# A change to a kernel

A Trainium2 kernel in Tile. Each change is traced through the code before it is run; then its result is given, and at the end why.

## The inputs

From the reference program:

~~~python
D_MODEL = 1024
BATCH = 1
SEQ = 2048
DEPTH = 1
HEAD_DIM = 64
D_MIX = D_MODEL
RG_WIDTH = 3 * D_MIX // 8
HG_WIDTH = 3 * D_MIX // 8
SC_WIDTH = D_MIX - RG_WIDTH - HG_WIDTH
RG_HEADS = RG_WIDTH // HEAD_DIM
HG_HEADS = HG_WIDTH // HEAD_DIM
RG_CONV = 4
SC_CONV = 3
FFN_CONV = 3
RG_C = 8.0
HG_CHUNK = 64
D_FF = 2816
PLE_DIM = 256
EPS = 1e-6
PROJ_SIZES = [RG_WIDTH, RG_WIDTH,
              HG_WIDTH, HG_WIDTH, HG_WIDTH, HG_WIDTH,
              SC_WIDTH, SC_WIDTH, SC_WIDTH]
N_PROJ = sum(PROJ_SIZES)
PROJ_SPLITS = [int(s) for s in np.cumsum(PROJ_SIZES)[:-1]]
kernel_name = 'hymba_style_rglru_hgrn2_shortconv_hybrid'
_drawn_inputs = setup_inputs
def setup_inputs(seed: int = 0) -> dict:
    key = jax.random.key(seed)
    ks = jax.random.split(key, 24)
    n = jax.random.normal
    f32 = jnp.float32
    u = jax.random.uniform(ks[10], (DEPTH, RG_WIDTH), f32, 0.9, 0.999)
    a0 = u ** (1.0 / RG_C)
    rg_lambda = jnp.log(a0) - jnp.log1p(-a0)
    return {
        'x': n(ks[0], (BATCH, SEQ, D_MODEL), f32),
        'p': n(ks[1], (DEPTH, BATCH, SEQ, PLE_DIM), f32),
        'norm_mix_gain': 1.0 + 0.02 * n(ks[2], (DEPTH, D_MODEL), f32),
        'w_in': n(ks[3], (DEPTH, D_MODEL, N_PROJ), f32) * D_MODEL ** -0.5,
        'rg_conv_w': n(ks[4], (DEPTH, RG_CONV, RG_WIDTH), f32) * RG_CONV ** -0.5,
        'rg_conv_b': 0.01 * n(ks[5], (DEPTH, RG_WIDTH), f32),
        'rg_w_r': n(ks[6], (DEPTH, RG_HEADS, HEAD_DIM, HEAD_DIM), f32) * HEAD_DIM ** -0.5,
        'rg_b_r': 0.01 * n(ks[7], (DEPTH, RG_HEADS, HEAD_DIM), f32),
        'rg_w_i': n(ks[8], (DEPTH, RG_HEADS, HEAD_DIM, HEAD_DIM), f32) * HEAD_DIM ** -0.5,
        'rg_b_i': 0.01 * n(ks[9], (DEPTH, RG_HEADS, HEAD_DIM), f32),
        'rg_lambda': rg_lambda,
        'hg_lower_bounds': 0.1 * n(ks[11], (DEPTH, HG_WIDTH), f32),
        'sc_conv_w': n(ks[12], (DEPTH, SC_CONV, SC_WIDTH), f32) * SC_CONV ** -0.5,
        'mix_out_gain': 1.0 + 0.02 * n(ks[13], (DEPTH, D_MIX), f32),
        'w_out': n(ks[14], (DEPTH, D_MIX, D_MODEL), f32) * D_MIX ** -0.5,
        'norm_ffn_gain': 1.0 + 0.02 * n(ks[15], (DEPTH, D_MODEL), f32),
        'ffn_w_up': n(ks[16], (DEPTH, D_MODEL, 2 * D_FF), f32) * D_MODEL ** -0.5,
        'ffn_conv_w': n(ks[17], (DEPTH, FFN_CONV, 2 * D_FF), f32) * FFN_CONV ** -0.5,
        'ffn_w_down': n(ks[18], (DEPTH, D_FF, D_MODEL), f32) * D_FF ** -0.5,
        'ple_w_proj': n(ks[19], (DEPTH, PLE_DIM, D_MODEL), f32) * PLE_DIM ** -0.5,
        'ple_w_gate': n(ks[20], (DEPTH, D_MODEL, D_MODEL), f32) * D_MODEL ** -0.5,
        'final_norm_gain': 1.0 + 0.02 * n(ks[21], (D_MODEL,), f32),
    }
def setup_inputs(seed=0):
    import zlib
    import numpy as np
    out = dict(_drawn_inputs(seed))
    spreads = {}
    factors = {'rg_b_r': 23.712,
     'rg_b_i': 8.0,
     'mix_out_gain': 4.031,
     'norm_ffn_gain': 5.063,
     'final_norm_gain': 7.536}
    for name, (base, spread) in spreads.items():
        noise = np.random.default_rng([zlib.crc32(name.encode()), seed]).standard_normal(out[name].shape)
        drawn = base * np.exp(spread * noise) if base else spread * noise
        out[name] = __import__('jax').numpy.asarray(drawn.astype(out[name].dtype))
    for name, factor in factors.items():
        out[name] = (out[name] * factor).astype(out[name].dtype)
    return out
~~~

## The kernel

This version passes the check below.

~~~python
from contextlib import ExitStack
import numpy as np
import concourse.bass as bass
import concourse.tile as tile
from concourse import mybir
from concourse._compat import with_exitstack
F32 = mybir.dt.float32
F32R = mybir.dt.float32r
I32 = mybir.dt.int32
AF = mybir.ActivationFunctionType
ALU = mybir.AluOpType
AX = mybir.AxisListType
P = 128
SEQ = 2048
NH = 2
TH = SEQ // NH
CH = 512
NC = TH // CH
D = 1024
KD = D // P
DFF = 2816
NJ = DFF // P
PLE = 256
NP = PLE // P
EPS = 1e-6
C = 64
NL = 6
KQ = KD // 2
VCOLS = [("g1", 8), ("g2", 8), ("g3", 8), ("gm", 8), ("rcw", 12), ("rcb", 3), ("rbr", 3), ("rbi", 3),
         ("lam", 3), ("hlb", 3), ("scw", 6), ("fcw", 132)]
VOFF = {}
NV = 0
for _n, _w in VCOLS:
    VOFF[_n] = NV
    NV += _w
KIDENT, KONES, KBLK = 0, 128, 129
NK = 257
@with_exitstack
def trunk(ctx, tc, xT, pT, w_in, w_out, w_up, w_down, w_pp, w_pg, wr_bd, wi_bd, vecs, consts, masks, out):
    nc = tc.nc
    cp = ctx.enter_context(tc.tile_pool(name="cp", bufs=1))
    wp = ctx.enter_context(tc.tile_pool(name="wp", bufs=3))
    bp = ctx.enter_context(tc.tile_pool(name="bp", bufs=40))
    dp = ctx.enter_context(tc.tile_pool(name="dp", bufs=1, space=bass.MemoryType.DRAM))
    sp = ctx.enter_context(tc.tile_pool(name="sp", bufs=4))
    mm = ctx.enter_context(tc.tile_pool(name="mm", bufs=2, space=bass.MemoryType.PSUM))
    sm = ctx.enter_context(tc.tile_pool(name="sm", bufs=4, space=bass.MemoryType.PSUM))
    ACT = nc.scalar.activation
    TT = nc.vector.tensor_tensor
    TS = nc.vector.tensor_scalar
    STT = nc.vector.scalar_tensor_tensor
    MUL, ADD, SUB = ALU.mult, ALU.add, ALU.subtract
    MM = nc.tensor.matmul
    uid = [0]
    last_split = [None, None]
    def nm(s):
        uid[0] += 1
        return f"{s}_{uid[0]}"
    def t4(name="t4", dt=F32):
        return bp.tile([P, TH], dt, tag="b", name=nm(name))
    def split_chunk(src, name, eng=None):
        t = t4(name, F32R)
        split(t[:, :CH], t[:, CH:], src, eng)
        return t
    def t2(name="t2"):
        return sp.tile([P, CH], F32, tag="t2", name=nm(name))
    def ps2(name="ps2"):
        return mm.tile([P, TH], F32, tag="mm", name=nm(name))
    def ps1(n=CH, name="ps1"):
        return sm.tile([P, n], F32, tag="sm", name=nm(name))
    def cks(c):
        return slice(c * CH, (c + 1) * CH)
    pools = {}
    def ftile(name, dt=F32):
        return pools["ff"].tile([P, TH], dt, tag="ff", name=nm(name))
    GROUPS = [[j, j + 1] for j in range(0, NJ - 2, 2)] + [[NJ - 2], [NJ - 1]]
    def ple_chunks(last):
        return [(0, CH), (CH, CH // 2), (CH + CH // 2, CH // 2)] if last else [(0, CH), (CH, CH)]
    def kc(w):
        return w.rearrange("p k c -> p (k c)")
    def raw_w(src):
        raw = wp.tile([P, D], F32, tag="wr", name=nm("wr"))
        dst = raw if len(src.shape) == 2 else raw.rearrange("p (a b) -> p a b", b=src.shape[2])
        nc.sync.dma_start(dst, src)
        return raw
    def whole(src, tile_of):
        raw = raw_w(src)
        hi, lo = tile_of("wh", F32R), tile_of("wl", F32R)
        split(hi, lo, raw)
        return hi, lo
    raws = {}
    QS = [slice(0, CH), slice(CH, D)]
    def raw_pair(ab):
        raw = wp.tile([P, D], F32, tag="wr", name=nm("wr"))
        for sl, src in zip(QS, ab):
            nc.sync.dma_start(raw[:, sl], src)
        return raw
    def quarter(j, i, k):
        return kc(w_up[i * NJ + j])[:, QS[k]]
    def raw_q(src):
        raw = pools["ff"].tile([P, CH], F32, tag="q", name=nm("q"), bufs=3)
        dst = raw if len(src.shape) == 2 else raw.rearrange("p (a b) -> p a b", b=src.shape[2])
        nc.sync.dma_start(dst, src)
        return raw
    def one(src):
        t = t4("wt", F32R)
        split(t[:, :CH], t[:, CH:], src)
        return t
    def sums(*key):
        raws[key] = pools["ff"].tile([P, D], F32, tag="s", name=nm("s"), bufs=1)
        return raws[key]
    def up_jobs(hf, j):
        a, b, s = (hf, j, 0), (hf, j, 1), (hf, j, 2)
        def load0():
            raws[a] = raw_pair((quarter(j, 0, 0), quarter(j, 1, 0)))
        def load1():
            raws[b] = raw_pair((quarter(j, 1, 1), quarter(j, 0, 1)))
        def s1():
            t = sums(*s)
            TT(t[:, QS[0]], raws[a][:, QS[1]], raws[b][:, QS[0]], op=ADD)
            TT(t[:, QS[1]], t[:, QS[0]], raws[a][:, QS[0]], op=SUB)
            return one(t[:, QS[0]])
        def s4():
            t = raws[s]
            TT(t[:, QS[0]], raws[b][:, QS[1]], t[:, QS[1]], op=SUB)
            return one(t[:, QS[0]])
        def s3():
            t = raws[s]
            TT(t[:, QS[1]], raws[a][:, QS[0]], raws[a][:, QS[1]], op=SUB)
            return one(t[:, QS[1]])
        if j == 0:
            return [(("f", hf, 0), load0, lambda: one(raws[a][:, QS[0]])),
                    (("f", hf, 1), None, lambda: one(raws[a][:, QS[1]])),
                    (("f", hf, 2), load1, lambda: one(raws[b][:, QS[1]])),
                    (("f", hf, 3), None, lambda: one(raws[b][:, QS[0]]))]
        return [((1, hf, j), load0, lambda: one(raws[a][:, QS[0]])),
                ((5, hf, j), load1, s1),
                ((6, hf, j), None, lambda: one(raws[s][:, QS[1]])),
                ((2, hf, j), None, lambda: one(raws[b][:, QS[1]])),
                ((3, hf, j), None, s4),
                ((7, hf, j), None, s3)]
    def last_job(hf, j):
        def load():
            raws[hf, j, 3] = raw_q(quarter(j, 1, 1))
        return (4, hf, j), load, lambda: one(raws[hf, j, 3])
    def down_jobs(hf, gi):
        js = GROUPS[gi]
        per = 4 // len(js)
        jobs = []
        for i in range(KD // per):
            def load(i=i):
                src = w_down[i * per : (i + 1) * per, :, js[0] : js[-1] + 1, :].rearrange("m p j c -> p m (j c)")
                raws[hf, gi, "d", i] = raw_q(src)
            jobs.append((("d", hf, gi, i), load, lambda i=i: one(raws[hf, gi, "d", i])))
        return jobs
    IN_UNITS = [9, 6, 12, 15, 10, 7, 13, 16, 11, 8, 14, 0, 3, 1, 4, 2, 5, 20, 22, 18, 21, 23, 19, 17]
    wlist = []
    for hf in range(NH):
        wlist += [(("in", hf, m), lambda m=m: whole(kc(w_in[m]), t4)) for m in IN_UNITS]
        wlist += [(("out", hf, c, m), lambda m=m: whole(kc(w_out[m]), t4)) for c in range(NC) for m in range(KD)]
        for j in range(NJ):
            jobs = up_jobs(hf, j)
            if j > 1:
                jobs.insert(2, last_job(hf, j - 1))
            wlist += jobs
            if j % 2 == 0 and j:
                wlist += down_jobs(hf, j // 2 - 1)
        wlist.append(last_job(hf, NJ - 1))
        for gi in range(len(GROUPS) - 2, len(GROUPS)):
            wlist += down_jobs(hf, gi)
        wlist += [(("pg", hf, t, m), lambda m=m: whole(kc(w_pg[m]), t4)) for t in range(len(ple_chunks(hf == NH - 1))) for m in range(KD)]
    wlist = [job if len(job) == 3 else (job[0], None, job[1]) for job in wlist]
    wat = {job[0]: i for i, job in enumerate(wlist)}
    wmade = {}
    wpos = [0, 0]
    def w_upto(n):
        while wpos[1] < min(n, len(wlist)):
            key, _, make = wlist[wpos[1]]
            while wpos[0] <= wpos[1]:
                load = wlist[wpos[0]][1]
                wpos[0] += 1
                if load:
                    load()
            wpos[1] += 1
            wmade[key] = make()
    def w_get(*key, ahead=2, loads=0):
        n = wat[key] + 1 + ahead
        w_upto(n)
        while wpos[0] < min(n + loads, len(wlist)):
            load = wlist[wpos[0]][1]
            wpos[0] += 1
            if load:
                load()
        return wmade.pop(key)
    def w_mlp(*key):
        return w_get(*key, ahead=3, loads=3)
    def split(hi, lo, src, eng=None):
        i = ACT(hi, src, AF.Copy)
        last_split[:] = i, (eng or nc.vector).tensor_tensor(lo, src, hi.bitcast(F32), op=SUB)
    def wsl(w, k):
        return w[0][:, k * P : (k + 1) * P], w[1][:, k * P : (k + 1) * P]
    def mm3(ps, wk, rk, start, stop, **kw):
        MM(ps, wk[0], rk[0], start=start, stop=False, **kw)
        MM(ps, wk[0], rk[1], start=False, stop=False, **kw)
        MM(ps, wk[1], rk[0], start=False, stop=stop, **kw)
    def hsl(t):
        return t[:, :CH], t[:, CH:]
    def proj_gen(ps, w, hs, order=None, k0=0, k1=KD):
        order = order or list(range(KD))
        for i in range(k0, k1):
            k = order[i]
            mm3(ps, wsl(w, k), hsl(hs[k]), i == 0, i == len(order) - 1)
            yield
    def run(g):
        for _ in g:
            pass
    kt = cp.tile([P, KBLK], F32, name="kt")
    ident = kt[:, KIDENT : KIDENT + P]
    onecol = kt[:, KONES : KONES + 1]
    blk = cp.tile([P, P], F32R, name="blk")
    ones = cp.tile([P, P], F32R, name="ones")
    vt = cp.tile([P, NV], F32, name="vt")
    def vec(name, i):
        o = VOFF[name] + i
        return vt[:, o : o + 1]
    epsc = cp.tile([P, 1], F32, name="epsc")
    class Norm:
        def __init__(self):
            self.acc = None
        def add(self, src, eng=None, big=False):
            n = src.shape[-1]
            sq = (t4("sq") if big else t2("sq"))[:, :n]
            ACT(sq, src, AF.Square)
            if self.acc is not None:
                (eng or nc.vector).tensor_tensor(self.acc, self.acc, sq, op=ADD)
            else:
                self.acc = sq
        def rstd(self):
            n = self.acc.shape[-1]
            t = t4("sqs", F32R)
            split(t[:, :n], t[:, CH : CH + n], self.acc)
            pm = ps1(n, "pm")
            MM(pm, ones, t[:, :n], start=True, stop=False)
            MM(pm, ones, t[:, CH : CH + n], start=False, stop=True)
            ACT(self.acc, pm, AF.Ln, bias=epsc)
            ACT(self.acc, self.acc, AF.Exp, scale=-0.5)
        def bcast(self):
            return self.acc
    def head_norm(y, gain, scale=1.0):
        sq = [t2("sqh") for _ in range(NC)]
        parts = []
        for c in range(NC):
            ACT(sq[c], y[:, cks(c)], AF.Square, scale=scale)
            parts.append(split_chunk(sq[c], "sqp"))
        yield
        yield
        for c in range(NC):
            pm = head_sum(parts[c], "pmh")
            ACT(sq[c], pm, AF.Ln, bias=epsc)
        for c in range(NC):
            ACT(sq[c], sq[c], AF.Exp, scale=-0.5)
            STT(y[:, cks(c)], y[:, cks(c)], gain, sq[c], op0=MUL, op1=MUL)
    def head_sum(parts, name):
        ps = ps1(name=name)
        MM(ps, blk, parts[:, :CH], start=True, stop=False)
        MM(ps, blk, parts[:, CH:], start=False, stop=True)
        return ps
    ms = cp.tile([P, 64], F32, name="ms")
    nc.vector.memset(ms, 0.0)
    lam = vt[:, VOFF["lam"] : VOFF["lam"] + 3]
    c_neg, c_y, c_s, c_s2, c_p, nc8, pc8 = (ms[:, 3 * i : 3 * i + 3] for i in range(7))
    lbw, lbs, hlb, hom = (ms[:, 24 + 3 * i : 27 + 3 * i] for i in range(4))
    g8 = ms[:, 40:43]
    def derived():
        TS(c_neg, lam, -1.0, None, op0=MUL)
        TT(c_y, lam, c_neg, op=ALU.min)
        ACT(c_y, c_y, AF.Exp)
        hl = vt[:, VOFF["hlb"] : VOFF["hlb"] + 3]
        TT(lbw, hl, hl, op=SUB)
        ACT(lbw, lbw, AF.Exp)
        nc.vector.reciprocal(lbs, lbw)
        TT(lbw, lbw, lbs, op=MUL)
        TT(hlb, lbw, lbw, op=SUB)
        TS(hom, hlb, -1.0, 1.0, op0=MUL, op1=ADD)
        TS(c_s, c_y, 2.0, None, op0=ADD)
        nc.vector.reciprocal(c_s2, c_s)
        TT(c_s, c_y, c_s2, op=MUL)
        TT(c_s2, c_s, c_s, op=MUL)
        nc.vector.memset(c_p, 1.0 / 17)
        for i in (15, 13, 11, 9, 7, 5, 3, 1):
            TT(c_p, c_p, c_s2, op=MUL)
            TS(c_p, c_p, 1.0 / i, None, op0=ADD)
        TT(c_p, c_p, c_s, op=MUL)
        TS(c_neg, c_neg, 0.0, None, op0=ALU.max)
        STT(c_p, c_p, 2.0, c_neg, op0=MUL, op1=ADD)
        TS(pc8, c_p, 8.0, None, op0=MUL)
        TS(nc8, c_p, -8.0, None, op0=MUL)
        TS(g8, vt[:, VOFF["gm"] + 3 : VOFF["gm"] + 6], 0.125, None, op0=MUL)
    utail = cp.tile([P, 3, 3], F32, name="utail")
    ctail = cp.tile([P, 2, 2], F32, name="ctail")
    ftail = cp.tile([P, 2 * NJ, 2], F32, name="ftail")
    hcar = cp.tile([P, 3], F32, name="hcar")
    scar = cp.tile([P, 3, C], F32, name="scar")
    def conv(dst, src, taps, bias, tail, first, last):
        n = len(taps)
        if bias is None:
            ACT(dst, src, AF.Copy, scale=taps[0])
        else:
            ACT(dst, src, AF.Identity, scale=taps[0], bias=bias)
        for d in range(1, n):
            STT(dst[:, d:TH], src[:, 0 : TH - d], taps[d], dst[:, d:TH], op0=MUL, op1=ADD)
            if not first:
                STT(dst[:, 0:d], tail[:, n - 1 - d : n - 1], taps[d], dst[:, 0:d], op0=MUL, op1=ADD)
        if not last:
            nc.vector.tensor_copy(tail, src[:, TH - n + 1 : TH])
    def h_apply(dst, xs, gain, pr, pool=()):
        for k in range(KD):
            s = t2("hx")
            STT(s, xs[k], vec(gain, k), pr, op0=MUL, op1=MUL)
            dst[k] = split_chunk(s, "h", nc.gpsimd if k in pool else None)
            yield
    def stats_stream(hf, c):
        n = Norm()
        for k in range(KD):
            s = t2("xs")
            nc.gpsimd.dma_start(s, xT[k, :, hf * TH + c * CH : hf * TH + (c + 1) * CH])
            n.add(s)
        n.rstd()
        return n
    nc.vector.memset(epsc, EPS)
    warm = cp.tile([P, 1], F32, name="warm")
    ACT(warm, epsc, AF.Square)
    t = t2("ones")[:, :P]
    nc.vector.memset(t, 1.0 / D)
    ACT(ones, t, AF.Copy)
    h = [[None] * KD for _ in range(NC)]
    x0 = [[], []]
    def x_load(xs, hf, c, eng):
        t0 = hf * TH + c * CH
        for k in range(0, KD, 2):
            t = t4("xl")
            eng.dma_start(t.rearrange("p (k t) -> p k t", k=2), xT[k : k + 2, :, t0 : t0 + CH].rearrange("k p t -> p k t"))
            xs += [t[:, :CH], t[:, CH:]]
    x_load(x0[0], 0, 0, nc.sync)
    nc.sync.dma_start(kt, consts[:, :KBLK])
    w_upto(1)
    nc.sync.dma_start(vt, vecs)
    w_upto(2)
    x_load(x0[1], 0, 1, nc.sync)
    norms = [Norm(), Norm()]
    for k in range(KD):
        norms[0].add(x0[0][k])
    norms[0].rstd()
    pr = norms[0].bcast()
    for k in range(KD):
        norms[1].add(x0[1][k], nc.gpsimd, True)
    run(h_apply(h[0], x0[0], "g1", pr))
    nc.vector.memset(hcar, 0.0)
    nc.vector.memset(scar, 0.0)
    for hf in range(NH):
        first, last = hf == 0, hf == NH - 1
        T0 = hf * TH
        mx = tc.alloc_tile_pool(name=f"mx{hf}", bufs=1)
        accs, qzs = [], []
        for i in range(NC):
            t = mx.tile([P, 8, P], F32, name=nm("acc"))
            nc.gpsimd.memset(t, 0.0)
            accs.append(t)
        for i in range(2):
            t = mx.tile([P, 8, 2, C], F32, name=nm("qz"))
            nc.gpsimd.memset(t, 0.0)
            qzs.append(t)
        y = [None] * KD
        z = {}
        rgw = mx.tile([P, 2, 2, 3, P], F32R, name=nm("rgw"))
        mk = mx.tile([P, NL - 1, C], I32, name=nm("mk"))
        def mixer_consts():
            nc.scalar.dma_start(mk, masks)
            for i, src in enumerate((wr_bd, wi_bd)):
                t = t4("rgw")[:, : 3 * P].rearrange("p (a b) -> p a b", b=P)
                nc.scalar.dma_start(t, src)
                split(rgw[:, i, 0], rgw[:, i, 1], t)
        def hg_f(j, ps):
            f, K = t4("f"), t4("K")
            ACT(f, ps, AF.Sigmoid)
            TS(f, f, hom[:, j : j + 1], hlb[:, j : j + 1], op0=MUL, op1=ADD)
            TS(K, f, -1.0, 1.0, op0=MUL, op1=ADD)
            T = t4("T")
            tl = [f]
            o = 0
            for l in range(NL):
                n = TH >> (l + 1)
                src = tl[-1].rearrange("p (n two) -> p n two", two=2)
                dst = T[:, o : o + n]
                TT(dst, src[:, :, 0], src[:, :, 1], op=MUL)
                tl.append(dst)
                o += n
            z["K", j], z["T", j] = K, tl
        def hg_q(j, ps):
            Q, dv = t4("Q"), t4("dv")
            ACT(Q, ps, AF.Silu)
            K, f = z["K", j], z["T", j][0]
            TT(dv, Q, K, op=MUL)
            TT(Q, Q, f, op=MUL)
            parts = [split_chunk(dv[:, cks(c)], "dp") for c in range(NC)]
            Kv, Qv, Fv = (t.rearrange("p (n two) -> p n two", two=2) for t in (K, Q, f))
            e = t2("l0")
            TT(e, Qv[:, :, 1], Kv[:, :, 0], op=MUL)
            parts.append(split_chunk(e, "lp"))
            TT(Qv[:, :, 1], Qv[:, :, 1], Fv[:, :, 0], op=MUL)
            TT(Kv[:, :, 0], Kv[:, :, 0], Fv[:, :, 1], op=MUL)
            z["Q", j], z["dv", j], z["dp", j] = Q, dv, parts
        def hg_v(j, ps):
            v = t4("v")
            ACT(v, ps, AF.Copy)
            z["v", j] = v
        def hg_g(j, ps):
            sg = t4("sg")
            ACT(sg, ps, AF.Silu)
            z["sg", j] = sg
            if y[3 + j] is not None:
                TT(y[3 + j], y[3 + j], sg, op=MUL)
        def rg_u(j, ps):
            u = t4("u")
            conv(u, ps, [vec("rcw", j * 4 + 3 - d) for d in range(4)], vec("rcb", j), utail[:, j, :], first, last)
            z["u", j] = u
            z["up", j] = [split_chunk(u[:, cks(c)], "up") for c in range(NC)]
        def rg_g(j, ps):
            g = t4("ge")
            ACT(g, ps, AF.Gelu_apprx_tanh)
            z["ge", j] = g
        def sc_c(j, ps):
            cc = t4("cc")
            ACT(cc, ps, AF.Copy)
            z["cc", j] = cc
        def sc_v(j, ps):
            cc, yt = z["cc", j], t4("ysc")
            TT(cc, cc, ps, op=MUL)
            conv(yt, cc, [vec("scw", j * 3 + 2 - d) for d in range(3)], None, ctail[:, j, :], first, last)
            z["y", j] = yt
        def sc_b(j, ps):
            TT(z["y", j], z["y", j], ps, op=MUL)
        EVAC = [(9, hg_f), (6, hg_q), (12, hg_v), (15, hg_g), (0, rg_u), (3, rg_g), (20, sc_c), (22, sc_v), (18, sc_b)]
        def evac(m, ps):
            for b0, fn in EVAC:
                if b0 <= m < b0 + (3 if b0 < 18 else 2):
                    fn(m - b0, ps)
        done = [0]
        def gemm():
            ws, pss = [w_get("in", hf, m) for m in IN_UNITS[:2]], [ps2("pz"), ps2("pz")]
            for c in range(NC):
                for i in range(2):
                    yield from proj_gen(pss[i][:, cks(c)], ws[i], h[c])
                    if c == NC - 1:
                        evac(IN_UNITS[i], pss[i])
                        done[0] += 1
            for m in IN_UNITS[2:]:
                w, ps = w_get("in", hf, m), ps2("pz")
                for c in range(NC):
                    yield from proj_gen(ps[:, cks(c)], w, h[c])
                evac(m, ps)
                done[0] += 1
        G = gemm()
        def fill(n):
            for _ in range(n):
                if next(G, 1) == 1:
                    return
        def fill_to(units):
            while done[0] < units and next(G, 1) is None:
                pass
        def weave(chain, units, steps):
            quanta = (units - done[0]) * NC * KD
            i = 0
            for _ in chain:
                i += 1
                fill(max(0, round(quanta * i / steps) - round(quanta * (i - 1) / steps)))
            fill_to(units)
        def hg_chain(j):
            K, Q, dv, v, tl = (z[n, j] for n in ("K", "Q", "dv", "v", "T"))
            parts = z["dp", j]
            Vv, Dv = (t.rearrange("p (n two) -> p n two", two=2) for t in (v, dv))
            e = t2("l0")
            for c in range(NC):
                pd = head_sum(parts[c], "pd")
                STT(dv[:, cks(c)], v[:, cks(c)], 64.0, pd, op0=MUL, op1=MUL)
            pd = head_sum(parts[NC], "pd")
            STT(e, Vv[:, :, 0], 64.0, pd, op0=MUL, op1=MUL)
            TT(Dv[:, :, 1], Dv[:, :, 1], e, op=ADD)
            for l in range(1, NL):
                hb = 1 << l
                n = TH // (2 * hb)
                qz = qzs[l % 2]
                Kv = K.rearrange("p (n two h) -> p n two h", two=2, h=hb)
                Qv = Q.rearrange("p (n two h) -> p n two h", two=2, h=hb)
                Tv = tl[l].rearrange("p (n two) -> p n two", two=2)
                for hd in range(2):
                    rows = slice(hd * C, (hd + 1) * C)
                    ACT(qz[rows, :, hd, :].rearrange("p a (n h) -> p a n h", h=hb),
                        Q[rows, :].rearrange("p (a n two h) -> p a n two h", a=8, two=2, h=hb)[:, :, :, 1, :], AF.Copy)
                TT(Qv[:, :, 1, :], Qv[:, :, 1, :], Tv[:, :, 0:1].to_broadcast([P, n, hb]), op=MUL)
                yield
                pls = []
                for c in range(NC):
                    pl = ps1(name="pl")
                    for t in range(4):
                        tk = c * CH + t * P
                        MM(pl[:, t * P : (t + 1) * P], K[:, tk : tk + P], qz[:, c * 4 + t].rearrange("p a b -> p (a b)"),
                           start=True, stop=True)
                    pls.append(pl)
                TT(Kv[:, :, 0, :], Kv[:, :, 0, :], Tv[:, :, 1:2].to_broadcast([P, n, hb]), op=MUL)
                for c in range(NC):
                    av = accs[c].rearrange("p a (n two h) -> p a n two h", two=2, h=hb)[:, :, :, 1, :]
                    mv = mk[:, l - 1, :].rearrange("p (n h) -> p n h", h=hb)[:, None, :, :].to_broadcast([P, 8, C // hb, hb])
                    nc.vector.copy_predicated(av, mv, pls[c].rearrange("p (a n h) -> p a n h", a=8, h=hb))
            yield
            prevS = scar[:, j, :]
            for c in range(NC):
                vT, kT = t2("vT"), t2("kT")
                for src, dst in ((v, vT), (K, kT)):
                    pt = ps1(name="pt")
                    for t in range(4):
                        tk = c * CH + t * P
                        nc.tensor.transpose(pt[:, t * P : (t + 1) * P], src[:, tk : tk + P], ident)
                    ACT(dst, pt, AF.Copy)
                yield
                pu = [ps1(4 * C, "pu"), ps1(4 * C, "pu")]
                for n in range(8):
                    t, rows = n // 2, slice((n % 2) * C, (n % 2) * C + C)
                    for hd in range(2):
                        cols = slice(t * P + hd * C, t * P + (hd + 1) * C)
                        MM(pu[n % 2][hd * C : (hd + 1) * C, t * C : (t + 1) * C], kT[rows, cols], vT[rows, cols],
                           start=True, stop=True)
                S = mx.tile([P, 8, C], F32, tag="S", name=nm("S"), bufs=2)
                Sin = []
                for n in range(8):
                    Sin.append(prevS)
                    STT(S[:, n, :], prevS, tl[NL][:, c * 8 + n : c * 8 + n + 1],
                        pu[n % 2][:, (n // 2) * C : (n // 2 + 1) * C], op0=MUL, op1=ADD)
                    prevS = S[:, n, :]
                pi = ps1(name="pi")
                for t in range(4):
                    for hd in range(2):
                        MM(pi[hd * C : (hd + 1) * C, t * P : (t + 1) * P], vT[:, t * P + hd * C : t * P + (hd + 1) * C],
                           accs[c][:, t * 2 + hd, :], start=True, stop=True)
                TT(dv[:, cks(c)], dv[:, cks(c)], pi, op=ADD)
                yield
                po = ps1(name="po")
                for n in range(8):
                    for hd in range(2):
                        rows = slice(hd * C, (hd + 1) * C)
                        MM(po[rows, n * C : (n + 1) * C], Sin[n][rows, :],
                           Q[rows, c * CH + n * C : c * CH + (n + 1) * C], start=True, stop=True)
                TT(dv[:, cks(c)], dv[:, cks(c)], po, op=ADD)
            if not last:
                nc.vector.tensor_copy(scar[:, j, :], prevS)
            yield from head_norm(dv, g8[:, j : j + 1], 0.125)
            if ("sg", j) in z:
                TT(dv, dv, z["sg", j], op=MUL)
            y[3 + j] = dv
        def rg_chain(j):
            u = z["u", j]
            parts = z["up", j]
            gates = [t4("r"), t4("ig")]
            for c in range(NC):
                for gi, bname in ((0, "rbr"), (1, "rbi")):
                    pg = ps1(name="pg")
                    mm3(pg, (rgw[:, gi, 0, j], rgw[:, gi, 1, j]), hsl(parts[c]), True, True)
                    ACT(gates[gi][:, cks(c)], pg, AF.Sigmoid, bias=vec(bname, j))
            r, ig = gates
            a = t4("a")
            ACT(a, r, AF.Exp, scale=nc8[:, j : j + 1])
            ACT(r, r, AF.Tanh, scale=pc8[:, j : j + 1])
            TT(u, u, ig, op=MUL)
            yield
            ACT(ig, a, AF.Square)
            STT(r, ig, 1.0, r, op0=ADD, op1=MUL)
            ACT(r, r, AF.Sqrt)
            TT(u, u, r, op=MUL)
            nc.vector.tensor_tensor_scan(u, a, u, 0.0 if first else hcar[:, j : j + 1], op0=MUL, op1=ADD)
            if not last:
                nc.vector.tensor_copy(hcar[:, j : j + 1], u[:, TH - 1 : TH])
            TT(u, u, z["ge", j], op=MUL)
            yield
            yield from head_norm(u, vec("gm", j))
            y[j] = u
        def sc_chain(j):
            yield
            yield from head_norm(z["y", j], vec("gm", 6 + j))
            y[6 + j] = z["y", j]
        order = [3, 4, 0, 1, 2, 6, 7, 5]
        ys = [[None] * KD for _ in range(NC)]
        def ysplit(k):
            for c in range(NC):
                ys[c][k] = split_chunk(y[k][:, cks(c)], "ys")
        if first:
            fill(6)
            norms[1].rstd()
            fill(5)
            run(h_apply(h[1], x0[1], "g1", norms[1].bcast(), (1, 3, 5)))
            with tc.issue_after(last_split[0].ins), tc.issue_after(last_split[1].ins):
                derived()
            t = t4("blk")[:, :P]
            nc.scalar.dma_start(t, consts[:, KBLK:])
            ACT(blk, t, AF.Copy)
        mixer_consts()
        fill_to(4)
        weave(hg_chain(0), 8, 13)
        weave(hg_chain(1), 11, 13)
        weave(hg_chain(2), 15, 13)
        weave(rg_chain(0), 17, 4)
        weave(rg_chain(1), 19, 4)
        weave(rg_chain(2), 21, 4)
        weave(sc_chain(0), 23, 3)
        for k in order[:6]:
            ysplit(k)
        weave(sc_chain(1), 24, 3)
        ysplit(7)
        mx.release()
        pools["ff"] = ff = tc.alloc_tile_pool(name=f"ff{hf}", bufs=6)
        x = [None] * KD
        xd = [dp.tile([P, TH], F32, name=nm("xd")) for _ in range(KD)]
        def out_evac(c, m, ps, n):
            xr = t2("xr")
            nc.gpsimd.dma_start(xr, xT[m, :, T0 + c * CH : T0 + (c + 1) * CH])
            if c == 0:
                x[m] = t4("x")
            TT(x[m][:, cks(c)], xr, ps, op=ADD)
            n.add(x[m][:, cks(c)])
            if c == NC - 1:
                nc.gpsimd.dma_start(xd[m], x[m])
        X = {i: [None] * KQ for i in range(1, 8)}
        h0, h1 = [], []
        def hx(dst, k, c, pr):
            STT(dst, x[k][:, cks(c)], vec("g2", k), pr, op0=MUL, op1=MUL)
        def h2_first(pr):
            for i in range(KQ):
                t = t4("h0")
                h0.extend([t[:, :CH], t[:, CH:]])
            for k in range(KD):
                hx(h0[k], k, 0, pr)
                X[1 if k < KQ else 2][k % KQ] = split_chunk(h0[k], "h")
                yield
        def h2_second(pr):
            for i in range(KQ):
                t = t4("h1")
                h1.extend([t[:, :CH], t[:, CH:]])
            for q in range(KQ):
                hx(h1[q], q, 1, pr)
                TT(h0[q], h1[q], h0[q], op=SUB)
                X[5][q] = split_chunk(h0[q], "h")
            yield
            for q in range(KQ):
                hx(h1[KQ + q], KQ + q, 1, pr)
                X[3][q] = split_chunk(h1[KQ + q], "h")
            yield
            for q in range(KQ):
                TT(h0[q], h1[KQ + q], h0[q], op=SUB)
                nc.gpsimd.tensor_tensor(h1[q], h1[KQ + q], h1[q], op=SUB)
                X[6][q] = split_chunk(h0[q], "h")
            yield
            for q in range(KQ):
                nc.gpsimd.tensor_tensor(h0[KQ + q], h0[KQ + q], h0[q], op=SUB)
                X[7][q] = split_chunk(h1[q], "h")
            yield
            for q in range(KQ):
                X[4][q] = split_chunk(h0[KQ + q], "h")
        norms = [Norm(), Norm()]
        happ = iter(())
        for c in range(NC):
            for m0 in range(0, KD, 2):
                ps = ps2("po2")
                pr2 = [ps[:, cks(0)], ps[:, cks(1)]]
                if c == 0 and m0 == 0:
                    ws = [w_get("out", hf, c, m) for m in range(2)]
                    for i in range(2):
                        run(proj_gen(pr2[i], ws[i], ys[c], order, 0, 6))
                    for i in range(2):
                        run(proj_gen(pr2[i], ws[i], ys[c], order, 6, 7))
                    ysplit(5)
                    for i in range(2):
                        run(proj_gen(pr2[i], ws[i], ys[c], order, 7, 8))
                        out_evac(c, m0 + i, pr2[i], norms[c])
                else:
                    for i in range(2):
                        g = proj_gen(pr2[i], w_get("out", hf, c, m0 + i), ys[c], order)
                        for q, _ in enumerate(g):
                            if q % 4 == 1:
                                next(happ, None)
                        out_evac(c, m0 + i, pr2[i], norms[c])
                        if c == 1 and m0 == 0:
                            if i == 0:
                                norms[0].rstd()
                            else:
                                happ = h2_first(norms[0].bcast())
        run(happ)
        acts = {}
        def prod(ps, w, xs_, start, stop):
            for q in range(KQ):
                mm3(ps, wsl(hsl(w), q), hsl(xs_[q]), start and q == 0, stop and q == KQ - 1, skip_group_check=True)
        C0, C1 = cks(0), cks(1)
        def conv_gu(m, zt):
            t = ftile("gu")
            conv(t, zt, [vec("fcw", m * 3 + 2 - d) for d in range(3)], None, ftail[:, m, :], first, last)
            return t
        zs, post = {}, {}
        def g_conv(j):
            zs[j, "g"] = conv_gu(j, zs[j, 0])
        def g_silu(j):
            g = zs[j, "g"]
            ACT(g, g, AF.Silu)
        def u_conv(j):
            zs[j, "u"] = conv_gu(NJ + j, zs[j, 1])
        def gu_mul(j):
            g = zs[j, "g"]
            TT(g, g, zs[j, "u"], op=MUL)
        def gu_split(j):
            hi, lo = t4("ahi", F32R), t4("alo", F32R)
            split(hi, lo, zs[j, "g"])
            acts[j] = (hi, lo)
        def up_first():
            w0, w1 = w_get("f", hf, 0), w_get("f", hf, 1)
            A, A2, BC = ps1(name="pa"), ps1(name="pa"), ps2("pbc")
            zg, zu = ftile("zg"), ftile("zu")
            prod(A, w0, X[1], True, False)
            ACT(zg[:, C1], A, AF.Copy)
            norms[1].rstd()
            prod(A2, w1, X[1], True, False)
            ACT(zu[:, C1], A2, AF.Copy)
            h2 = h2_second(norms[1].bcast())
            next(h2)
            w2 = w_get("f", hf, 2, ahead=1)
            prod(A, w2, X[2], False, True)
            ACT(zg[:, C0], A, AF.Copy)
            next(h2)
            w3 = w_get("f", hf, 3, ahead=0)
            prod(A2, w3, X[2], False, True)
            ACT(zu[:, C0], A2, AF.Copy)
            prod(BC[:, C0], w0, X[5], True, False)
            prod(BC[:, C1], w1, X[5], True, False)
            next(h2)
            prod(BC[:, C0], w2, X[3], False, True)
            TT(zg[:, C1], zg[:, C1], BC[:, C0], op=ADD)
            prod(BC[:, C1], w3, X[3], False, True)
            TT(zu[:, C1], zu[:, C1], BC[:, C1], op=ADD)
            zs[0, 0], zs[0, 1] = zg, zu
            g_conv(0)
            run(h2)
        banks = {}
        def last_prod(j):
            A, zu = banks.pop(j), zs[j, 1]
            prod(A, w_mlp(4, hf, j), X[4], False, True)
            ACT(zu[:, C0], A, AF.Copy)
        def up(j):
            A, B = ps1(name="pa"), ps1(name="pb")
            banks[j] = A
            zg, zu = zs[j, 0], zs[j, 1] = ftile("zg"), ftile("zu")
            prod(A, w_mlp(1, hf, j), X[1], True, False)
            ACT(zg[:, C0], A, AF.Copy)
            if j % 2 == 0 or j == 1:
                g_silu(j - 1)
            prod(B, w_mlp(5, hf, j), X[5], True, False)
            ACT(zu[:, C1], B, AF.Copy)
            if j > 1:
                last_prod(j - 1)
            u_conv(j - 1)
            prod(A, w_mlp(6, hf, j), X[6], False, False)
            ACT(zg[:, C1], A, AF.Copy)
            gu_mul(j - 1)
            Cc = ps1(name="pc")
            prod(Cc, w_mlp(2, hf, j), X[2], True, True)
            TT(zg[:, C0], zg[:, C0], Cc, op=ADD)
            gu_split(j - 1)
            prod(B, w_mlp(3, hf, j), X[3], False, True)
            TT(zg[:, C1], zg[:, C1], B, op=ADD)
            prod(A, w_mlp(7, hf, j), X[7], False, False)
            TT(zu[:, C1], zu[:, C1], A, op=ADD)
            g_conv(j)
        xs = [[None] * KD for _ in range(NC)]
        def xsplit(c, k):
            xs[c][k] = split_chunk(x[k][:, cks(c)], "xs")
        def down_pair(gi, todo):
            js = GROUPS[gi]
            for m in range(KD):
                if m % 2 == 0:
                    w = w_mlp("d", hf, gi, m // 2)
                ps = ps2("pdn")
                for c in range(NC):
                    for i, j in enumerate(js):
                        mm3(ps[:, cks(c)], wsl(hsl(w), m % 2 * 2 + i), [a[:, cks(c)] for a in acts[j]], i == 0, i == 1)
                st = t4("st")
                ACT(st, ps, AF.Copy)
                nc.gpsimd.dma_start(xd[m], st, accum_op=ADD)
                if m == 0:
                    todo()
        def down_last(gi, todo=None):
            j = GROUPS[gi][0]
            w = [w_mlp("d", hf, gi, i) for i in range(2)]
            for c in range(NC):
                for m in range(KD):
                    ps = ps1(name="pdn")
                    mm3(ps, wsl(hsl(w[m // 4]), m % 4), [a[:, cks(c)] for a in acts[j]], True, True)
                    TT(x[m][:, cks(c)], x[m][:, cks(c)], ps, op=ADD)
                    if gi == len(GROUPS) - 1:
                        xsplit(c, m)
                    if todo and c == 0 and m == 5:
                        todo()
        def stats_steps():
            for c in range(NC):
                n = Norm()
                for k in range(KD):
                    s = t2("xs")
                    nc.sync.dma_start(s, xT[k, :, T0 + TH + c * CH : T0 + TH + (c + 1) * CH])
                    n.add(s)
                    yield
                n.rstd()
                nstats.append(n)
        up_first()
        nstats = []
        stats = iter(()) if last else stats_steps()
        for j in range(1, NJ):
            up(j)
            if j > 1:
                next(stats, None)
            if j % 2 == 0:
                down_pair(j // 2 - 1, lambda: g_silu(j))
        run(stats)
        for m in range(KD):
            x[m] = t4("x")
            nc.gpsimd.dma_start(x[m], xd[m])
        j = NJ - 1
        g_silu(j)
        last_prod(j)
        u_conv(j)
        gu_mul(j)
        down_last(len(GROUPS) - 2, lambda: gu_split(j))
        down_last(len(GROUPS) - 1)
        ff.release()
        pl = tc.alloc_tile_pool(name=f"pl{hf}", bufs=1)
        pws = []
        for i in range(2):
            raw = wp.tile([P, D], F32, tag="wr", name=nm("wr"))
            hi, lo = (pl.tile([P, D], F32R, name=nm("pw")) for _ in range(2))
            nc.sync.dma_start(raw.rearrange("p (m a) -> p m a", m=4), w_pp[4 * i : 4 * i + 4].rearrange("m p k c -> p m (k c)"))
            split(hi, lo, raw)
            pws.append((hi, lo))
        def finish(sl, n, big):
            pr = n.bcast()
            w = sl.stop - sl.start
            for m in range(KD):
                s = (t4("o") if big else pl.tile([P, CH], F32, tag="o", name=nm("o"), bufs=2))[:, :w]
                STT(s, x[m][:, sl], vec("g3", m), pr, op0=MUL, op1=MUL)
                nc.sync.dma_start(out[m, :, T0 + sl.start : T0 + sl.stop], s)
                yield
        hn = [[None] * KD for _ in range(NC)]
        todo = iter(())
        before = None
        chunks = ple_chunks(last)
        for ci, (t0, n) in enumerate(chunks):
            c, o = t0 // CH, t0 % CH
            sl = slice(t0, t0 + n)
            raw, phi, plo = t4("pr"), t4("ph", F32R), t4("pl", F32R)
            nc.sync.dma_start(raw[:, : NP * n].rearrange("p (k t) -> p k t", k=NP),
                              pT[:, :, T0 + t0 : T0 + t0 + n].rearrange("k p t -> p k t"))
            split(phi[:, : NP * n], plo[:, : NP * n], raw[:, : NP * n])
            if ci == 1 and not last:
                xn = [[], []]
                for i in range(NC):
                    x_load(xn[i], hf + 1, i, nc.gpsimd)
                h0 = h_apply(hn[0], xn[0], "g1", nstats[0].bcast(), (1, 3, 5, 7))
            norm = Norm()
            for m in range(KD):
                pp = ps1(n, name="pp")
                for k in range(NP):
                    wk = [a[:, ((m % 4) * NP + k) * P : ((m % 4) * NP + k + 1) * P] for a in pws[m // 4]]
                    mm3(pp, wk, (phi[:, k * n : (k + 1) * n], plo[:, k * n : (k + 1) * n]), k == 0, k == NP - 1)
                ps = ps2("pgt")[:, :n]
                w = w_get("pg", hf, ci, m)
                for k in range(KD):
                    t = xs[c][k]
                    mm3(ps, wsl(w, k), (t[:, o : o + n], t[:, CH + o : CH + o + n]), k == 0, k == KD - 1)
                    if k % 4 == 1:
                        next(todo, None)
                g = t2("g")[:, :n]
                ACT(g, ps, AF.Sigmoid)
                TT(g, g, pp, op=MUL)
                TT(x[m][:, sl], x[m][:, sl], g, op=ADD)
                norm.add(x[m][:, sl])
                if ci and m == (1 if n < CH else 0):
                    before[1].rstd()
                if ci and m == (3 if n < CH else 1):
                    run(todo)
                    todo = finish(*before, last and ci > 1)
                    if not last:
                        todo = zip(todo, h0)
            before = (sl, norm)
        run(todo)
        if not last:
            run(h_apply(hn[1], xn[1], "g1", nstats[1].bcast(), (1, 3, 5, 7)))
        before[1].rstd()
        run(finish(*before, last))
        pl.release()
        h = hn
def _tiles(w, nk):
    k, m = w.shape
    return np.ascontiguousarray(w.reshape(nk, P, m // P, P).transpose(2, 1, 0, 3))
def _cols(v):
    return v.reshape(-1, P).T
def _consts():
    k = np.zeros((P, NK), np.float32)
    k[:, KIDENT : KIDENT + P] = np.eye(P)
    k[:, KONES] = 1.0
    for i in range(2):
        k[i * 64 : i * 64 + 64, KBLK + i * 64 : KBLK + i * 64 + 64] = 1.0 / 64
    s = np.arange(P)[:, None]
    mk = np.zeros((P, NL - 1, C), np.int32)
    for l in range(1, NL):
        hb = 1 << l
        i = np.arange(C)[None, :]
        t = (i // hb) * 2 * hb + hb + i % hb
        mk[:, l - 1, :] = (s // (2 * hb) == t // (2 * hb)) & (s % (2 * hb) < hb)
    return k, mk
def kernel(**inputs):
    import concourse.bacc as _bacc
    from concourse.bass_utils import run_bass_kernel_spmd as _run
    a = {k: np.asarray(v) for k, v in inputs.items()}
    def blockdiag(w):
        o = np.zeros((P, 3, P), np.float32)
        for i in range(6):
            r = (i % 2) * 64
            o[r : r + 64, i // 2, r : r + 64] = w[0, i]
        return o
    def taps(w):
        n, c = w.shape
        return w.reshape(n, c // P, P).transpose(2, 1, 0).reshape(P, -1)
    parts = {
        "g1": _cols(a["norm_mix_gain"][0]), "g2": _cols(a["norm_ffn_gain"][0]), "g3": _cols(a["final_norm_gain"]),
        "gm": _cols(a["mix_out_gain"][0]), "rcw": taps(a["rg_conv_w"][0]), "rcb": _cols(a["rg_conv_b"][0]),
        "rbr": _cols(a["rg_b_r"][0].reshape(-1)), "rbi": _cols(a["rg_b_i"][0].reshape(-1)),
        "lam": _cols(a["rg_lambda"][0]), "hlb": _cols(a["hg_lower_bounds"][0]), "scw": taps(a["sc_conv_w"][0]),
        "fcw": taps(a["ffn_conv_w"][0]),
    }
    consts, masks = _consts()
    arrs = [
        ("xT", np.ascontiguousarray(a["x"][0].T).reshape(KD, P, SEQ)),
        ("pT", np.ascontiguousarray(a["p"][0, 0].T).reshape(NP, P, SEQ)),
        ("w_in", _tiles(a["w_in"][0], KD)),
        ("w_out", _tiles(a["w_out"][0], KD)),
        ("w_up", _tiles(a["ffn_w_up"][0], KD)),
        ("w_down", _tiles(a["ffn_w_down"][0], NJ)),
        ("w_pp", _tiles(a["ple_w_proj"][0], NP)),
        ("w_pg", _tiles(a["ple_w_gate"][0], KD)),
        ("wr_bd", blockdiag(a["rg_w_r"])),
        ("wi_bd", blockdiag(a["rg_w_i"])),
        ("vecs", np.ascontiguousarray(np.concatenate([parts[n] for n, _ in VCOLS], 1))),
        ("consts", consts),
        ("masks", masks),
    ]
    nc = _bacc.Bacc("TRN2", target_bir_lowering=False, num_devices=1, dynamic_dma_scratch_size=1024)
    arrays, args = {}, []
    for n, v in arrs:
        arrays["in_" + n] = v
        args.append(nc.dram_tensor("in_" + n, v.shape, mybir.dt.from_np(v.dtype), kind="ExternalInput").ap())
    args.append(nc.dram_tensor("out_y", (KD, P, SEQ), F32, kind="ExternalOutput").ap())
    with tile.TileContext(nc) as tc:
        trunk(tc, *args)
    r = _run(nc, [arrays], core_ids=[0])
    o = r.results[0]["out_y"]
    return np.ascontiguousarray(o.reshape(D, SEQ).T).reshape(1, SEQ, D)
~~~

## The check

Each version is built for the chip and then run in the instruction-level simulator with its race detector on. The run must end, and the outputs must be finite and agree with the reference within bounds. A version can fail by a data race, a semaphore race, a deadlock, NaN or inf, wrong values, a read of memory that it has not written, or a refusal by the build. The simulator fills memory that was never written with NaN and refuses most reads of bytes that still belong to an earlier tile. Tile gives a tile its slot at its first write; tiles of one tag take their slots in the order in which the code first writes them, while other ready work may be reordered; a deadlock over slots is found when the kernel is built.

## Change 1, to the kernel above

~~~diff
--- before.py
+++ after.py
@@ -224,6 +224,7 @@
         o = VOFF[name] + i
         return vt[:, o : o + 1]
     epsc = cp.tile([P, 1], F32, name="epsc")
+    lnc = cp.tile([P, 1], F32, name="lnc")
     class Norm:
         def __init__(self):
             self.acc = None
@@ -242,8 +243,13 @@
             pm = ps1(n, "pm")
             MM(pm, ones, t[:, :n], start=True, stop=False)
             MM(pm, ones, t[:, CH : CH + n], start=False, stop=True)
+            v = t2("nr")[:, :n]
             ACT(self.acc, pm, AF.Ln, bias=epsc)
-            ACT(self.acc, self.acc, AF.Exp, scale=-0.5)
+            ACT(self.acc, self.acc, AF.Exp, scale=-0.5, bias=lnc)
+            u = v
+            ACT(u, self.acc, AF.Square)
+            STT(u, pm, EPS, u, op0=ADD, op1=MUL)
+            STT(self.acc, u, 1.5 * 2.0 ** (1 / 3), self.acc, op0=SUB, op1=MUL)
         def bcast(self):
             return self.acc
     def head_norm(y, gain, scale=1.0):
@@ -328,6 +334,7 @@
         n.rstd()
         return n
     nc.vector.memset(epsc, EPS)
+    nc.vector.memset(lnc, -np.log(2.0) / 3)
     warm = cp.tile([P, 1], F32, name="warm")
     ACT(warm, epsc, AF.Square)
     t = t2("ones")[:, :P]
@@ -345,6 +352,7 @@
     nc.sync.dma_start(kt, consts[:, :KBLK])
     w_upto(1)
     nc.sync.dma_start(vt, vecs)
+    TS(vt[:, VOFF["g1"] : VOFF["gm"]], vt[:, VOFF["g1"] : VOFF["gm"]], -1.0, None, op0=MUL)
     w_upto(2)
     x_load(x0[1], 0, 1, nc.sync)
     norms = [Norm(), Norm()]
~~~

### Trace

1. Hunks in order.
   - `lnc`: a new [128,1] F32 tile in `cp`.
   - `rstd`: one new `t2("nr")` tile (pool `sp`, tag "t2", bufs=4), a bias on Exp, an ACT Square and two STTs. `pm` (tag "sm") is read once more.
   - A memset of `lnc`.
   - An in-place TS on `vt` columns `VOFF["g1"] : VOFF["gm"]`, that is 0:24.

2. Does the arithmetic still give rstd? Let r = (v+EPS)^-0.5. Exp with bias -ln2/3 gives 0.7937r. Squared and multiplied by v+EPS, this gives 0.62996. Subtracting 1.5·1.259921 = 1.889882 leaves -1.259921, and times 0.7937r that is -r. The sign is negative, so every consumer must meet a negated gain.

3. Consumers of `bcast()` are `h_apply` with "g1", `hx` with "g2" and `finish` with "g3". Those gains occupy columns 0–7, 8–15 and 16–23, exactly the range TS negates. `g8` and `head_norm` use "gm" from column 24, and `head_norm` does not call `rstd`. The signs cancel.

4. Are the operands legal? `STT(u, pm, EPS, u, ...)` has one PSUM tensor and one SBUF tensor; the Trainium skill's PSUM page allows VectorE at most one PSUM tensor input. Output and in1 are the same elements, so nothing is shifted. Widths agree: `pm`, `v` and `acc` are all n wide, 512 or 256. `lnc` is written by a memset ahead of the first `rstd`. TS follows the `vecs` DMA and precedes each gain read, through tracked accesses to `vt`. These points close.

5. Does the longer `pm` life block the "sm" tag? Nothing in `rstd` claims another "sm" tile before `pm` is last read, and its release needs only `nr` and `acc`. Everything then hinges on `nr` getting a slot.

6. Slots of "t2", first calls. For `norms[0]` at the start: `acc` and `nr` live, 2 of 4. The start's `norms[1]` accumulates in t4 (`big`), so only `nr` counts there. Out phase, c=1, m0=0, i=0: acc0, acc1 and `nr` make 3; the following `xr` is the fourth, and the next `sq` waits for a release that needs no later tile. In `up_first`, acc0 is done after `run(happ)`: acc1 and `nr`, 2.

7. Stats in the MLP of hf=0: `n.add(s)` without `big`, so each accumulator is a "t2" tile. First trip of c: acc_a and `nr`. Second: acc_a, acc_b and `nr`, 3. Afterwards acc_a and acc_b stay live, because their readers are the "g1" `h_apply` calls in the tail of hf=0.

8. Tail of hf=0: `ple_chunks(False)` gives two chunks of 512. Chunk 0 leaves n0.acc live, since its `rstd` comes in chunk 1. Held: acc_a, acc_b, n0. `g` and `sq` pass in turn through the fourth slot.

9. Chunk 1, m=0: `g` takes and frees the fourth slot. `norm.add(x[m][:, sl])` then makes its `sq` the accumulator n1. Held: acc_a, acc_b, n0, n1, which is 4 of 4. Next, n=CH makes `if ci and m == (1 if n < CH else 0)` true at m=0, and `before[1].rstd()` runs. Its Square into `u` is the first write of `nr` and needs a fifth slot.

10. Can any of the four be released first?
   - n0: its last readers are the `finish` STTs, which need the final STT of this same `rstd`, which needs `nr`.
   - acc_a: its readers are the STTs of `h_apply(hn[0], ...)`, each writing `t2("hx")`, a tile later than `nr` in tag order.
   - acc_b: its readers are likewise `hx` writes, later still.
   - n1: it is accumulated by the later m=1..7 `sq` tiles and read at the end.

   All four wait on `nr` or on tiles behind it.

11. The earlier code is full at the same point too: the next claim is `g` at m=1. There `rstd` claimed no slot, and the `finish` STTs write "o" tiles from `pl`, so they could be reordered ahead, free n0 and admit `g`. The new tile sits between n0 and its release, so that escape is gone.

12. Hf=1 has no `nstats`, so its tail has room, but hf=0 is built first. The cycle in step 10 does not depend on schedule: first writes of the tag follow code order. Values and operands look right, so the forecast is a slot deadlock found at build, at chunk 1 of the first half's tail.

Verdict before the run: it deadlocks (chance of passing: 4 in 100).

### Result

The version deadlocked.

~~~text
DeadlockException: Deadlock detected!
Tile wr_1475_9393 (needed by I-9394, InstDMACopy from kernel.py::84) is waiting for a slot of tag 'wr' of pool 'wp' (bufs=3); all of that tag's slots are held by wr_1436_9210, wr_1449_9271, wr_1462_9332.
Tile nr_1413_9090 (needed by I-9093, InstActivation from kernel.py::250) is waiting for a slot of tag 't2' of pool 'sp' (bufs=4); all of that tag's slots are held by sq_1343_8701, sq_1410_9082, sq_605_4021, sq_880_5832.
Tile pgt_1435_9209 (needed by I-9216, InstMatmult from kernel.py::203) is waiting for a slot of tag 'mm' of pool 'mm' (bufs=2); all of that tag's slots are held by pgt_1415_9103, pgt_1422_9148.
Tile pp_1447_9263 (needed by I-9264, InstMatmult from kernel.py::203) is waiting for a slot of tag 'sm' of pool 'sm' (bufs=4); all of that tag's slots are held by pm_1412_9087, pp_1414_9096, pp_1421_9141, pp_1434_9202.
If the tiles on a line above must be live at the same time, raise bufs= for their tag or give some of them another tag.
  line 972, in kernel: with tile.TileContext(nc) as tc:
~~~

## Trying a fix

Steps 9 and 10 found it: nr_1413_9090 waits for the fifth "t2" slot; sq_605 and sq_880 are the statistics, sq_1343 is n0 and sq_1410 is n1. The scratch needs a slot outside "t2"; `t4` supplies it without new memory, because "sqs" frees one just before.

~~~diff
--- before.py
+++ after.py
@@ -244,5 +244,5 @@
             MM(pm, ones, t[:, :n], start=True, stop=False)
             MM(pm, ones, t[:, CH : CH + n], start=False, stop=True)
-            v = t2("nr")[:, :n]
+            v = t4("nr")[:, :n]
             ACT(self.acc, pm, AF.Ln, bias=epsc)
             ACT(self.acc, self.acc, AF.Exp, scale=-0.5, bias=lnc)
~~~

Claims on "t2" return to those of the passing kernel. In tag "b", `nr` directly follows "sqs", whose last readers are the two matmuls into `pm`; at worst `nr` takes that slot, and its own release needs no later tile. The remaining risk is that all 40 slots are contended and later `t4` claims now queue behind the matmuls, or that an untested numerical fault was hidden. The refinement arithmetic and gain signs agree, so passing is likely. Chance of passing: 90 in 100.

The patched version passed the check.

The pass confirms that moving `nr` to tag "b" removes the slot deadlock; the patched version was not run on a chip. The patch cures the fault and keeps the whole change: the refinement step and the negated gains stay. It gives up one of the 40 "b" slots while each `rstd` runs, so a later `t4` tile may wait for its last STT.

## Why change 1 failed

A tile gets its slot at its first write, and tiles of one tag are first written in code order. So a scratch tile claimed while its tag is full needs a holder whose last reader depends on neither that scratch tile nor a tile of the tag written after it. With `v = t2("nr")[:, :n]` no such holder exists. Before the change `rstd` claimed no slot in "t2", so `finish` could free chunk 0's sum.

On a chip. The build stops while the instructions are being ordered, so no program exists and nothing reaches a chip.

The trace in hindsight. The forecast was right. Steps 8 to 10 decided it: three sums held, the fourth at chunk 1's m=0, then `nr` as the fifth claim, with no holder able to leave first. Step 5 left the "sm" question resting on `nr`, and the message's "sm" line, where `pm` is among the holders, agrees. Step 11 explains why the unchanged code escapes; its passing agrees, though the order Tile chose is not printed. The patched version keeps the arithmetic of steps 2 and 3, so its pass supports them.

To carry over. When a helper gains a scratch tile from a tag that also holds long-lived accumulators, count the live tiles at every call of the helper. Where they already fill the tag, check that at least one holder's last reader depends neither on the scratch tile, and so not on the helper's own result, nor on a tile of that tag first written later.
